# A change to a kernel

A Trainium2 kernel in raw Bass. Each change is traced through the code before it is run; then its result is given, and at the end why.

## The inputs

From the reference program:

~~~python
D_MODEL = 1024
BATCH = 1
SEQ = 512
DEPTH = 1
EPS = 1e-6
ROPE_THETA = 500000.0
ROT_FRAC = 4
GLA_HEADS = 4
GLA_DK = 64
GLA_DV = 128
GLA_GATE_RANK = 16
GLA_TAU = 16.0
GLA_CHUNK = 64
DSA_HEADS = 8
DSA_HD = 64
IDX_HEADS = 8
IDX_DIM = 64
DSA_TOPK_MAX = 256
Q_BLOCK = 128
N_GROUPS = 4
EXPERTS_PER_GROUP = 8
N_EXPERTS = N_GROUPS * EXPERTS_PER_GROUP
EXPERT_TOPK = 2
D_EXPERT = D_MODEL // 4
N_BRANCHES = 2
N_MOD = 6
GLA_QK = GLA_HEADS * GLA_DK
GLA_V = GLA_HEADS * GLA_DV
DSA_W = DSA_HEADS * DSA_HD
IDX_Q = IDX_HEADS * IDX_DIM
SPLIT_SIZES = (GLA_QK, GLA_QK, GLA_V, GLA_V, GLA_GATE_RANK,
               DSA_W, DSA_W, DSA_W, IDX_Q, IDX_DIM, IDX_HEADS,
               N_BRANCHES * D_MODEL)
D_IN = sum(SPLIT_SIZES)
kernel_name = "hybrid_gla_dsa_hmoe_block"
_drawn_inputs = setup_inputs
def setup_inputs(seed: int = 0) -> dict:
    key = jax.random.key(seed)
    ks = jax.random.split(key, 32)
    D = D_MODEL
    def nrm(k, shape, scale):
        return jax.random.normal(k, shape, jnp.float32) * scale
    def gain(k, n):
        return 1.0 + 0.02 * jax.random.normal(k, (DEPTH, n), jnp.float32)
    return {
        "x": nrm(ks[0], (BATCH, SEQ, D), 1.0),
        "c": nrm(ks[1], (BATCH, D), 1.0),
        "positions": jnp.broadcast_to(jnp.arange(SEQ, dtype=jnp.int32), (BATCH, SEQ)),
        "w_ada": nrm(ks[2], (DEPTH, D, N_MOD * D), 0.2 * D ** -0.5),
        "b_ada": nrm(ks[3], (DEPTH, N_MOD * D), 0.02),
        "g_pre_mix": gain(ks[4], D),
        "g_post_mix": gain(ks[5], D),
        "g_pre_ffn": gain(ks[6], D),
        "g_post_ffn": gain(ks[7], D),
        "w_in": nrm(ks[8], (DEPTH, D, D_IN), D ** -0.5),
        "w_gla_a2": nrm(ks[9], (DEPTH, GLA_GATE_RANK, GLA_QK), GLA_GATE_RANK ** -0.5),
        "b_gla_a": nrm(ks[10], (DEPTH, GLA_QK), 0.1),
        "g_gla_out": gain(ks[11], GLA_DV),
        "g_idx_k": gain(ks[12], IDX_DIM),
        "w_proj_gla": nrm(ks[13], (DEPTH, GLA_V, D), GLA_V ** -0.5),
        "w_proj_dsa": nrm(ks[14], (DEPTH, DSA_W, D), DSA_W ** -0.5),
        "w_out": nrm(ks[15], (DEPTH, D, D), D ** -0.5),
        "w_router_g": nrm(ks[16], (DEPTH, D, N_GROUPS), D ** -0.5),
        "b_router_g": nrm(ks[17], (DEPTH, N_GROUPS), 0.01),
        "w_router_e": nrm(ks[18], (DEPTH, D, N_EXPERTS), D ** -0.5),
        "b_router_e": nrm(ks[19], (DEPTH, N_EXPERTS), 0.01),
        "w_e_gate": nrm(ks[20], (DEPTH, N_EXPERTS, D, D_EXPERT), D ** -0.5),
        "w_e_up": nrm(ks[21], (DEPTH, N_EXPERTS, D, D_EXPERT), D ** -0.5),
        "w_e_down": nrm(ks[22], (DEPTH, N_EXPERTS, D_EXPERT, D), D_EXPERT ** -0.5),
    }
def setup_inputs(seed=0):
    import zlib
    import numpy as np
    out = dict(_drawn_inputs(seed))
    spreads = {}
    factors = {'g_pre_mix': 4.93,
     'g_post_mix': 8.0,
     'g_pre_ffn': 2.994,
     'g_post_ffn': 8.0,
     'b_gla_a': 5.221,
     'g_gla_out': 7.908,
     'g_idx_k': 6.909,
     'b_router_g': 5.991,
     'b_router_e': 5.545}
    for name, (base, spread) in spreads.items():
        noise = np.random.default_rng([zlib.crc32(name.encode()), seed]).standard_normal(out[name].shape)
        drawn = base * np.exp(spread * noise) if base else spread * noise
        out[name] = __import__('jax').numpy.asarray(drawn.astype(out[name].dtype))
    for name, factor in factors.items():
        out[name] = (out[name] * factor).astype(out[name].dtype)
    return out
~~~

## The kernel

This version passes the check below. Parts that the changes do not touch are left out, as marked.

~~~python
from contextlib import ExitStack
import numpy as np
import concourse.bass as bass
from concourse import mybir
ALU = mybir.AluOpType
ACT = mybir.ActivationFunctionType
F32 = mybir.dt.float32
F32R = mybir.dt.float32r
BF16 = mybir.dt.bfloat16
I32 = mybir.dt.int32
U32 = mybir.dt.uint32
AX = mybir.AxisListType
P = 128
D = 1024
SEQ = 512
TT = SEQ // P
# ... lines 17 to 61 left out
def layer(nc, x, c, positions, w_ada, b_ada, g_pre_mix, g_post_mix, g_pre_ffn, g_post_ffn, w_in,
# ... lines 63 to 77 left out
    with ExitStack() as ctx:
        place = {}
        def sb(name, shape, dt=F32):
            place[name] = (nc.sbuf_base + 31) // 32 * 32
            return ctx.enter_context(nc.sbuf_tensor(name, shape, dt))
        def rounded(name, n):
            return nc.alloc_sbuf_tensor_at(name + "_r", [P, n], F32R, offset=place[name])
        def sem(name):
            return ctx.enter_context(nc.semaphore(name))
        arena = sb("arena", [P, 4 * WELEM])
        yc = arena[:, 4 * 4096:6 * 4096].rearrange("p (t w n) -> p t w n", t=TT, w=2)
# ... lines 89 to 114 left out
        yb = sig_mem[:, 0:2048].rearrange("p (b n) -> p b n", b=2)
# ... lines 116 to 119 left out
        last_hot = sig_mem[:, 3584:4096].rearrange("p (t n) -> p t n", t=TT)
# ... lines 121 to 132 left out
        gfb = gla_mem[:, 2048:3072]
# ... lines 134 to 162 left out
        st = sb("st", [P, 64])
# ... lines 164 to 177 left out
        rt = rtmp_mem[:, 0:64].rearrange("p (a t) -> p a t", t=TT)
# ... lines 179 to 204 left out
        home = {key: ((0, 1), (3, 2))[n % 2] for n, key in enumerate(split_order)}
# ... lines 206 to 210 left out
        split_at = {key: 4 * n for n, key in enumerate(["h"] + split_order[:8] + ["g", "q"] + split_order[8:])}
# ... lines 212 to 251 left out
        names = ["A0", "A1", "S0", "S1", "T0", "T1", "O", "G"]
        ps, bank = {}, {}
        for n in names:
            ps[n] = ctx.enter_context(nc.psum_tensor("ps" + n, [P, 512], F32))
            bank[n] = Bank(sem(n + "_full"), sem(n + "_free"))
        ld_x = [sem(f"ld_x{t}") for t in range(TT)]
        ld_vec, ld_rows, ld_pos = (sem(n) for n in ("ld_vec", "ld_rows", "ld_pos"))
        ld_small, ld_rt = sem("ld_small"), sem("ld_rt")
        ring_in = [sem(f"ring_in{i}") for i in range(4)]
        ring_out = sem("ring_out")
        const_ready = sem("const_ready")
        vT_ready, rowb_ready, c_ready = sem("vT_ready"), sem("rowb_ready"), sem("c_ready")
        ss_ready, rs_ready, xn_ready = sem("ss_ready"), sem("rs_ready"), sem("xn_ready")
        hraw, h_ready = sem("hraw"), sem("h_ready")
        mrow_ready = sem("mrow_ready")
        sin_in, sin_out, rope_ready = sem("sin_in"), sem("sin_out"), sem("rope_ready")
        stage_in, stage_roped = sem("stage_in"), sem("stage_roped")
        ikw_in, ki_ready, wi_ready = sem("ikw_in"), sem("ki_ready"), sem("wi_ready")
        qiT_ready, kiT_ready, qT_ready, kT_ready, val_ready = (sem(n) for n in ("qiT_ready", "kiT_ready", "qT_ready", "kT_ready", "val_ready"))
        gaT_ready, z_in, zexp_ready, b_ready = (sem(n) for n in ("gaT_ready", "z_in", "zexp_ready", "b_ready"))
        relu_ready, relu_used = sem("relu_ready"), sem("relu_used")
        s_masked, p_exp, p_ready = (sem(n) for n in ("s_masked", "p_exp", "p_ready"))
        pT_ready, ob_ready = [sem("pT_ready0"), sem("pT_ready1")], sem("ob_ready")
        gqk_ready, gv_ready, gs_in, gs_ready = (sem(n) for n in ("gqk_ready", "gv_ready", "gs_in", "gs_ready"))
        ex_in, ex_exp, ex_ready = (sem(n) for n in ("ex_in", "ex_exp", "ex_ready"))
        kN_ready, sc_ready, state_ready, oss_ready, oms_ready, osq_ready, oan_ready, oa_ready = (
            sem(n) for n in ("kN_ready", "sc_ready", "state_ready", "oss_ready", "oms_ready", "osq_ready", "oan_ready", "oa_ready"))
        sig_ready, mix_ready = sem("sig_ready"), sem("mix_ready")
        mixT_ready = [sem("mixT_act"), sem("mixT_dve")]
        h2T_ready = [sem("h2T_dve"), sem("h2T_act")]
        h2g_ready = [sem("h2g_dve"), sem("h2g_act")]
        gd_ready = sem("gd_ready")
        ld_xr = [sem("ld_xr0"), sem("ld_xr1")]
        rss_ready, rms_ready, rsq_ready, x1_ready, xss_ready, xms_ready, xsq_ready, xn2_ready = (
            sem(n) for n in ("rss_ready", "rms_ready", "rsq_ready", "x1_ready", "xss_ready", "xms_ready", "xsq_ready", "xn2_ready"))
        xr_ready = sem("xr_ready")
        out_order = [(0, 0), (0, 1), (1, 0), (1, 1), (2, 0), (3, 0), (2, 1), (3, 1)]
        xn2_stored = [sem("xn2_stored0"), sem("xn2_stored1")]
        ge_in, ge_out, em_ready, pos_ready = (sem(n) for n in ("ge_in", "ge_out", "em_ready", "pos_ready"))
        slot_ready, ada_out, spread_rows = sem("slot_ready"), sem("ada_out"), sem("spread_rows")
        ada_in = [sem("ada_in0"), sem("ada_in1"), sem("ada_in2")]
        we_in, wd_in = [sem(f"we_in{z}") for z in range(3)], [sem(f"wd_in{z}") for z in range(3)]
        mod_stored, ld_ffn = sem("mod_stored"), sem("ld_ffn")
        xg_in = [sem("xg_in0"), sem("xg_in1")]
        idx_set, silu_ready, act_ready, actT_ready, yb_ready = (
            sem(n) for n in ("idx_set", "silu_ready", "act_ready", "actT_ready", "yb_ready"))
        y_stored, yb_act = [sem("y_stored0"), sem("y_stored1")], sem("yb_act")
        yc_in = [sem(f"yc_in{t}") for t in range(TT)]
        fw_ready, fss_ready, fms_ready, fsq_ready, fin_ready, out_done = (
            sem(n) for n in ("fw_ready", "fss_ready", "fms_ready", "fsq_ready", "fin_ready", "out_done"))
        dstep, pstep, h2m_ready, xg_clear = (sem(n) for n in ("dstep", "pstep", "h2m_ready", "xg_clear"))
        c32_ready, lnv_ready, lnq_ready = (sem(n) for n in ("c32_ready", "lnv_ready", "lnq_ready"))
        we_last = [sem("we_last0"), sem("we_last1")]
# ... lines 305 to 311 stand in the diff
        items = [("ada", 0, q) for q in range(4)]
        items += [("in", O_IQ), ("in", O_DK), ("in", O_DQ), ("in", O_DV), ("in", O_GQ), ("in", O_GG), ("in", O_GV)]
        items += [("in", O_BG), ("in", O_BG + D), ("proj", 0), ("in", O_BG + 512), ("in", O_BG + D + 512), ("proj", 1)]
        items += [("out", 0), ("out", 1)]
        item_at = {it: n for n, it in enumerate(items)}
        def slot_of(it):
            if it in splits:
                return splits[it][0]
            return area[ada_spot[it[2]] if it[0] == "ada" else 2]
        def ring_wait(eng, it):
            n = item_at[it]
            extra = sum(1 for m, o in enumerate(items[:n + 1]) if m % 4 == n % 4 and o[0] == "proj")
            eng.wait_ge(ring_in[n % 4], 16 * (n // 4 + 1 + extra))
        def filled(eng, turn, name=None):
            name = name or where[turn]
            eng.wait_ge(bank[name].full, bank[name].at[turn] + 1)
            return ps[name], bank[name].free
        @block.tensor
        def _(pe):
            def take(name, turn):
                n = bank[name].turn(turn)
                if n:
                    pe.wait_ge(bank[name].free, n)
                return ps[name]
            flip = {"T": 0, "A": 0}
            def take_next(kind, turn):
                name = f"{kind}{flip[kind] % 2}"
                flip[kind] += 1
                where[turn] = name
                return take(name, turn), bank[name].full
            pe.wait_ge(const_ready, 1)
            pe.wait_ge(ld_vec, 16 * 7)
            t, full = take_next("T", "vec")
            nc.tensor.transpose(t[:, 0:90], vrows[:, :], ident[0:90, 0:90]).then_inc(full, 1)
            pe.wait_ge(const_ready, 2)
            pe.wait_ge(ld_rows, 16 * 4)
            g = take("G", "rows")
            nc.tensor.matmul(g[:, 0:228], ones[0:1, :], rows[:, :], start=True, stop=True).then_inc(bank["G"].full, 1)
            for k in range(KD):
                t, full = take_next("T", ("x", k))
                for tt in range(TT):
                    if k == 0:
                        pe.wait_ge(xn_ready, tt + 1)
                    last = nc.tensor.transpose(t[:, tt * P:(tt + 1) * P], x_in[:, tt, k * P:(k + 1) * P], ident[:, :])
                last.then_inc(full, 1)
            def ada(grp):
                if grp == 0:
                    pe.wait_ge(c32_ready, 1)
                a, full = take_next("A", ("ada", grp))
                for k in range(KD):
                    it = ("ada", grp, k // 2)
                    if k % 2 == 0:
                        ring_wait(pe, it)
# ... lines 365 to 590 left out
            def gate_rows(dg, tag, names):
                for n, name in enumerate(names):
                    g = take(name, (tag, n))
                    nc.tensor.matmul(g[:, :], ones[:, :], dg[:, n * 512:(n + 1) * 512], start=True, stop=True).then_inc(bank[name].full, 1)
            def branches(n, cb):
                split_wait(("proj", n))
                w = parts(("proj", n), KD)
                for b, key in enumerate(("g", "q")):
# ... lines 599 to 619 left out
            def x1_turn(tt):
                for half in range(2):
                    pe.wait_ge(x1_ready, 2 * tt + half + 1)
                    t, full = take_next("T", ("x1", tt, half))
                    for q in range(4):
                        k = 4 * half + q
# ... lines 626 to 643 left out
            def out_first():
                a = [take_next("A", ("out", 0, n)) for n in range(2)]
                for part in range(2):
                    for n in range(2):
                        split_wait(("out", n))
                        w = parts(("out", n), KD)
                        for k in range(4 * part, 4 * part + 4):
# ... lines 651 to 653 left out
                        if part:
# ... lines 655 to 688 left out
            def slots(tt):
                s = take("S1", "slots") if tt == 0 else ps["S1"]
# ... lines 691 to 703 left out
            def first_rows(tt):
                pe.wait_ge(hot_ready, tt + 1)
                for half in range(2):
                    t = take(f"T{half}", "first_rows") if tt == 0 else ps[f"T{half}"]
                    for q in range(4):
                        last = nc.tensor.matmul(t[:, q * P:(q + 1) * P], x1(tt)[:, (4 * half + q) * P:(4 * half + q + 1) * P], first_hot[:, tt, :], start=(tt == 0 and q == 0), stop=(tt == TT - 1 and q == 3))
                    if tt == TT - 1:
                        last.then_inc(bank[f"T{half}"].full, 1)
# ... lines 712 to 739 left out
            def turn_rows(j, b, loads):
                pe.wait_ge(xg_in[b], 16 * (loads + 1))
                for half in range(2):
                    name = f"T{half}"
                    pe.wait_ge(bank[name].free, base[name] + j)
                    for q in range(4):
                        k = 4 * half + q
                        last = nc.tensor.transpose(ps[name][:, q * P:(q + 1) * P], xg[:, b, k * P:(k + 1) * P], ident[:, :])
                    last.then_inc(bank[name].full, 1)
            def gate_up_product(j, b, z, loads, g, g_turn, half_pair=None):
                pe.wait_ge(bank[g].free, base[g] + g_turn)
                pe.wait_ge(we_in[z], 16 * 4 * (loads + 1))
                for k in range(KD):
# ... lines 753 to 755 left out
                    for q, w in enumerate(gu_sets[z]):
                        gu = w.rearrange("p (g k f) -> p g k f", g=2, k=KD)[:, :, k, :]
                        last = nc.tensor.matmul(ps[g][64 * q:64 * q + 64, :].rearrange("p (g f) -> p g f", g=2), h2g[:, b, k, 64 * q:64 * q + 64], gu,
                                                start=(k == 0), stop=(k == KD - 1))
                last.then_inc(bank[g].full, 1)
            def turn_last_hot():
                pe.wait_ge(hot_ready, TT + 1)
                s = take("S1", "last_hot")
                for tt in range(TT):
                    last = nc.tensor.transpose(s[:, tt * P:(tt + 1) * P], last_hot[:, tt, :], ident[:, :])
                last.then_inc(bank["S1"].full, 1)
            def turn_act(j, b):
                pe.wait_ge(act_ready, j + 1)
                pe.wait_ge(bank["O"].free, base["O"] + j)
                for q in range(2):
                    last = nc.tensor.transpose(ps["O"][:, q * P:(q + 1) * P], aact[:, b, q * P:(q + 1) * P], ident[:, :])
                last.then_inc(bank["O"].full, 1)
            def down_product(j, b, z, loads):
                pe.wait_ge(actT_ready, j + 1)
                pe.wait_ge(wd_in[z], 16 * 2 * (loads + 1))
                for n in range(2):
                    name = f"A{n}"
                    pe.wait_ge(bank[name].free, base[name] + j)
                    for kf in range(2):
                        for q in range(2):
                            last = nc.tensor.matmul(ps[name][64 * q:64 * q + 64, :], actT[:, b, kf, 64 * q:64 * q + 64],
                                                    down_sets[z][q][:, D * kf + 512 * n:D * kf + 512 * (n + 1)], start=(kf == 0), stop=(kf == 1))
                    last.then_inc(bank[name].full, 1)
            for j in range(NPAIR):
                gate_up_product(j, j % 2, j % 3, j // 3, MOE_G[j % 2], j // 2, j - (NPAIR - 2) if j >= NPAIR - 2 else None)
                if j == 0:
                    all_ranks()
                if j == 2:
                    more_slots()
                if j == NPAIR - 1:
                    pe.wait_ge(slot_ready, 2)
                    n_ov = pe.value_load(ovi[0:1, NOV:NOV + 1], min_val=0, max_val=NOV // 2)
                if 0 < j <= OWN_DOWN:
                    turn_act(j - 1, (j - 1) % 2)
                if j < NPAIR - 1:
                    turn_rows(j + 1, (j + 1) % 2, j // 2)
                if 0 < j <= OWN_DOWN:
                    down_product(j - 1, (j - 1) % 2, (j - 1) % 3, (j - 1) // 3)
                if j == 4:
                    turn_last_hot()
                if j >= OWN_DOWN:
                    turn_act(j, j % 2)
                    down_product(j, j % 2, j % 3, j // 3)
            with pe.If(n_ov > 0):
                with pe.Fori(0, n_ov) as v:
                    turn_rows(NPAIR + v, 0, NPAIR // 2 - 1 + v)
                    gate_up_product(NPAIR + v, 0, 1, OV_LOADS + v, "G", NPAIR // 2 + v)
                    turn_act(NPAIR + v, 0)
                    down_product(NPAIR + v, 0, 1, OV_LOADS + v)
            def last_part(tt):
                for half, (name, turns) in enumerate(sum_banks[tt]):
                    if name == "S1":
                        take("S1", "sum")
                    else:
# ... lines 815 to 832 stand in the diff
        @block.sync
        def _(sp):
            for tt in range(TT):
                sp.dma_start(x_in[:, tt, :], x_v[:, tt, :]).then_inc(ld_x[tt], 16)
            vecs = (g_pre_mix, g_pre_ffn, g_post_mix, g_post_ffn)
            for n, v in enumerate(vecs):
                sp.dma_start(vrows[8 * n:8 * n + 8, :], v[0].rearrange("(k p) -> k p", p=P)).then_inc(ld_vec, 16)
            sp.dma_start(vrows[32:34, :], b_gla_a[0].rearrange("(k p) -> k p", p=P)).then_inc(ld_vec, 16)
            sp.dma_start(vrows[34:42, :], c[0].rearrange("(k p) -> k p", p=P)).then_inc(ld_vec, 16)
            sp.dma_start(vrows[42:90, :], b_ada[0].rearrange("(k p) -> k p", p=P)).then_inc(ld_vec, 16)
            def load(n):
                it = items[n]
                if n >= 4:
                    sp.wait_ge(ring_out, {4: 1, 5: 2, 6: 3, 18: 15}.get(n, n - 1))
                dst, s = slot_of(it), ring_in[n % 4]
                if it[0] == "ada":
                    grp, q = it[1:]
                    sp.dma_start(dst.rearrange("p (k n) -> p k n", k=2), ada_v[:, 2 * q:2 * q + 2, grp * 2048:(grp + 1) * 2048]).then_inc(s, 16)
                elif it[0] == "in":
                    sp.dma_start(dst.rearrange("p (k n) -> p k n", k=KD), win_v[:, :, it[1]:it[1] + 512]).then_inc(s, 16)
                elif it[0] == "proj":
                    w = dst.rearrange("p (b k n) -> p b k n", b=2, k=4)
                    for b, src in enumerate((pg_v, pd_v)):
                        sp.dma_start(w[:, b, :, :], src[:, :, it[1] * 512:(it[1] + 1) * 512]).then_inc(s, 16)
                else:
                    sp.dma_start(dst.rearrange("p (k n) -> p k n", k=KD), wo_v[:, :, it[1] * 512:(it[1] + 1) * 512]).then_inc(s, 16)
            for n in range(4):
                load(n)
            load(4)
            load(5)
            sp.dma_start(w_small[:, :, 0:RANK], win_v[:, :, O_GA:O_GA + RANK]).then_inc(ld_small, 16)
            sp.dma_start(w_small[:, :, RANK:NS], win_v[:, :, O_IK:O_IK + 72]).then_inc(ld_small, 16)
            sp.dma_start(a2[:, :], w_gla_a2[0]).then_inc(ld_small, 16)
            def ada_load(m):
                if m == 2:
                    sp.wait_ge(h_ready, KD)
                if m >= 3:
                    sp.wait_ge(ada_out, m - 2)
                sp.dma_start(adab[m % 3], ada_v[:, m % KD, (1 + m // KD) * 2048:(2 + m // KD) * 2048]).then_inc(ada_in[m % 3], 16)
            for n in list(range(6, 17)) + [18, 17]:
                if n == 6:
                    for m in range(6):
                        ada_load(m)
                if n == 7:
                    for m in range(6, 2 * KD):
                        ada_load(m)
                load(n)
                if n == 8:
                    sp.dma_start(w_rt[:, :, 0:GROUPS], w_router_g[0].rearrange("(k p) n -> p k n", p=P)).then_inc(ld_rt, 16)
                    sp.dma_start(w_rt[:, :, GROUPS:], w_router_e[0].rearrange("(k p) n -> p k n", p=P)).then_inc(ld_rt, 16)
            def gate_up(z, q, e):
                for n, src in enumerate((weg_v, weu_v)):
                    dst = gu_sets[z][q][:, 2048 * n:2048 * (n + 1)]
                    sp.dma_start(dst, src[bass.ds(e, 1), :, :].rearrange("a p n -> p (a n)")).then_inc(we_in[z], 16)
            def first_gate_up(q):
                for n, src in enumerate((w_e_gate, w_e_up)):
# ... lines 889 to 926 left out
            for j in range(NPAIR - 2, NPAIR):
                z = j % 3
                sp.wait_ge(bank[MOE_G[(j - 3) % 2]].full, moe_base[MOE_G[(j - 3) % 2]] + (j - 3) // 2 + 1)
                for half in range(2):
                    part = slice(1024 * half, 1024 * (half + 1))
                    for q in range(2):
                        for n, src in enumerate((weg_v, weu_v)):
                            sp.dma_start(gu_sets[z][q][:, 2048 * n:2048 * (n + 1)][:, part], src[2 * j + q][:, part]).then_inc(we_last[j - (NPAIR - 2)] if half else we_in[z], 16)
# ... lines 935 to 946 left out
            for tt in range(TT):
                sp.dma_start(yc[:, tt, :, :], y_v[tt]).then_inc(yc_in[tt], 16)
# ... lines 949 to 951 left out
            for half in range(2):
                part = slice(512 * half, 512 * (half + 1))
                sp.wait_ge(fin_ready, TT + half)
                sp.dma_start(out_v[:, TT - 1, part], x1(TT - 1)[:, part]).then_inc(out_done, 16)
            sp.wait_ge(out_done, 16 * (TT + 1))
        @block.gpsimd
        def _(pool):
            def step(ins):
                pstep_n[0] += 1
                ins.then_inc(pstep, 1)
                pool.wait_ge(pstep, pstep_n[0])
# ... lines 963 to 1009 left out
            for n, src in enumerate((g_pre_ffn[0], b_ada[0, 3 * D:4 * D], b_ada[0, 4 * D:5 * D], mod_dram[0], mod_dram[1])):
# ... lines 1011 to 1051 left out
            def scatter(column, b):
                pool.indirect_dma_start(out=y_dram, out_offset=bass.IndirectOffsetOnAxis(ap=column, axis=0), in_=yb[:, b, :], in_offset=None,
# ... lines 1054 to 1082 left out
        def _(act):
            scratch = kv[:, 0:D]
            for tt in range(TT):
                act.wait_ge(ld_x[tt], 16)
                nc.scalar.activation(scratch[:, 0:D], x_in[:, tt, :], ACT.Square, accum_out=st[:, tt:tt + 1]).then_inc(ss_ready, 1)
# ... lines 1088 to 1112 left out
            def split_hi(key, q=None):
                src, _, hi = splits[key]
                part = slice(None) if q is None else slice(1024 * q, 1024 * (q + 1))
                nc.scalar.copy(hi[:, part], src[:, part]).then_inc(hi_ready, 4 if q is None else 1)
# ... lines 1117 to 1209 left out
            def sigmoid(half, ab, tt):
                turn = (("in", O_BG + ab * D + 512 * half), tt)
                if half:
                    act.wait_ge(mix_ready, tt + 1)
                simple(turn, sig[:, ab, tt, :], sig_ready, half * 2 * TT + ab * TT + tt + 1, func=ACT.Sigmoid)
# ... lines 1215 to 1223 left out
            def gla_squares(ch):
                for h in range(GLA_H):
                    o, _ = filled(act, ("o", ch), "GO"[h % 2])
                    r = h // 2
                    nc.scalar.activation(gscr, o[:, r * P:(r + 1) * P], ACT.Square, accum_out=st[:, 16 + h:17 + h]).then_inc(oss_ready, 1)
# ... lines 1229 to 1231 left out
            for u in range(NU + 1):
# ... lines 1233 to 1239 left out
                if u < NU:
                    for hh in range(2):
                        act.wait_ge(s_masked, 2 * u + hh + 1)
                        z = 4 * (u % 2)
                        nc.scalar.activation(prob[:, u % 2, hh, 0:n], prob[:, u % 2, hh, 0:n], ACT.Exp, bias=sm[:, hh, z:z + 1],
                                             scale=-1.0, accum_out=sm[:, hh, z + 2:z + 3]).then_inc(p_exp, 1)
# ... lines 1246 to 1298 left out
            for ab, key in enumerate((("in", O_BG + D + 512), ("proj", 1))):
# ... lines 1300 to 1309 left out
            def out_squares(tt, n):
                a, _ = filled(act, ("out", tt, n))
                nc.scalar.activation(scratch[:, 0:512], a[:, :], ACT.Square, accum_out=st[:, 29:30] if n else st[:, 56 + tt:57 + tt]).then_inc(rss_ready, 1)
# ... lines 1313 to 1316 left out
            def squares(tt):
# ... lines 1318 to 1320 left out
                nc.scalar.activation(scratch[:, 0:D], x1(tt), ACT.Square, accum_out=st[:, 33:34]).then_inc(xss_ready, 1)
                act.wait_ge(xss_ready, tt + 1)
            def turned(tt):
                if tt >= 2:
                    filled(act, ("lg", tt - 2), "G")
                for half in range(2) if tt == TT - 1 else (1,):
                    t, free = filled(act, ("x1", tt, half))
                    nc.scalar.copy(h2T[:, tt % 2, 4 * half:4 * half + 4, :], t[:, :].rearrange("p (k n) -> p k n", k=4)).then_inc(h2T_ready[half], 1)
                    act.wait_ge(h2T_ready[half], tt + 1)
# ... lines 1330 to 1373 left out
            def gate_copy():
                filled(act, "slots", "S1")
                act.wait_ge(hot_ready, TT)
                for n in range(2):
                    g, free = filled(act, ("gf", n), f"A{n}")
                    nc.scalar.copy(gfb[:, n * 512:(n + 1) * 512], g[:, :]).then_inc(free, 1)
            def rows_taken(j, b, scale=scale2, shift=shift2):
                act.wait_ge(bank["T1"].full, moe_base["T1"] + j + 1)
                for q in range(4):
                    shifted(h2g[:, b, 4 + q, :], ps["T1"][:, q * P:(q + 1) * P], 4 + q, h2g_ready[1], scale, shift)
                act.wait_ge(h2g_ready[1], 4 * j + 4)
                act.sem_inc(bank["T1"].free, 1)
            def gate_silu(j, b, g, g_turn):
                act.wait_ge(bank[g].full, moe_base[g] + g_turn + 1)
                nc.scalar.activation(gact[:, b, :], ps[g][:, 0:DE], ACT.Silu).then_inc(silu_ready, 1)
            def act_taken(j, b):
                act.wait_ge(bank["O"].full, moe_base["O"] + j + 1)
                nc.scalar.copy(actT[:, b, :, :], ps["O"][:, 0:DE].rearrange("p (k n) -> p k n", k=2)).then_inc(actT_ready, 1)
                act.wait_ge(actT_ready, j + 1)
                act.sem_inc(bank["O"].free, 1)
            def y_right(j, b, stores):
                act.wait_ge(bank["A1"].full, moe_base["A1"] + j + 1)
                if stores is not None:
                    act.wait_ge(y_stored[b], 16 * stores)
                nc.scalar.copy(yb[:, b, 512:1024], ps["A1"][:, :]).then_inc(yb_act, 1)
                act.wait_ge(yb_act, j + 1)
                act.sem_inc(bank["A1"].free, 1)
            rows_taken(0, 0, scale_n, shift_n)
            act.wait_ge(ge_in, 1)
            nc.scalar.activation(gp[:, :, 0:GROUPS], gp[:, :, 0:GROUPS], ACT.Exp)
            nc.scalar.activation(rt[:, 4, :], rt[:, 3, :], ACT.Exp).then_inc(ge_out, 1)
            for j in range(NPAIR):
                if j:
                    rows_taken(j, j % 2)
                if j == 2:
                    act.wait_ge(yb_ready, 1)
                if 2 <= j <= OWN_DOWN + 1:
                    y_right(j - 2, j % 2, (j - 1) // 2 if j >= 3 else None)
                if j > OWN_DOWN:
                    y_right(j - 1, (j - 1) % 2, j // 2)
                if j == NPAIR - 1:
                    n_ov = act.value_load(ovi[0:1, NOV:NOV + 1], min_val=0, max_val=NOV // 2)
                gate_silu(j, j % 2, MOE_G[j % 2], j // 2)
                if j == 0:
                    gate_copy()
                if 0 < j <= OWN_DOWN:
                    act_taken(j - 1, (j - 1) % 2)
                if j >= OWN_DOWN:
                    act_taken(j, j % 2)
            y_right(NPAIR - 1, 1, NPAIR // 2)
            with act.If(n_ov > 0):
                with act.Fori(0, n_ov) as v:
                    rows_taken(NPAIR + v, 0)
                    gate_silu(NPAIR + v, 0, "G", NPAIR // 2 + v)
                    act_taken(NPAIR + v, 0)
                    y_right(NPAIR + v, 0, NPAIR // 2 + v)
            scratch2 = stage_mem[:, 0:D]
            def first_choice(tt):
# ... lines 1432 to 1441 stand in the diff
                    nc.scalar.activation(scratch2[:, 512 * half:512 * (half + 1)], ps[name][:, :], ACT.Square, accum_out=st[:, n:n + 1]).then_inc(fms_ready, 1)
            def rooted(tt):
# ... lines 1444 to 1458 stand in the diff
            def step(ins):
                dn[0] += 1
                ins.then_inc(dstep, 1)
                dve.wait_ge(dstep, dn[0])
            V = nc.vector
            def rsqrt_in(dst, src, n):
                return V.tensor_scalar(dst, src, 1.0 / n, EPS, ALU.mult, ALU.add)
            t, free = filled(dve, "vec")
            V.tensor_copy(vT[:, :], t[:, 0:90]).then_inc(vT_ready, 1)
            dve.wait_ge(vT_ready, 1)
            dve.sem_inc(free, 1)
            dve.wait_ge(ld_pos, 16)
            step(V.tensor_copy(posf[:, :], posi[:, :]))
            for j in range(HALF):
                freq = float(np.power(np.float32(THETA), np.float32(-j * 2.0 / ROT)))
                V.tensor_scalar(rope[:, 0, :, j], posf[:, :], freq, None, ALU.mult).then_inc(sin_in, 1)
            dve.wait_ge(sin_in, HALF)
            magic = 1.5 * 2 ** 23
            step(V.tensor_scalar(rope[:, 1, :, :], rope[:, 0, :, :], 1 / (2 * np.pi), magic, ALU.mult, ALU.add))
            step(V.tensor_scalar(rope[:, 1, :, :], rope[:, 1, :, :], magic, None, ALU.subtract))
            rest = 2 * np.pi
            for bits in (2 ** 8, 2 ** 18, None):
                part = round(rest * bits) / bits if bits else rest
                rest -= part
                step(V.scalar_tensor_tensor(rope[:, 0, :, :], rope[:, 1, :, :], -part, rope[:, 0, :, :], ALU.mult, ALU.add))
            V.tensor_scalar(rope[:, 0, :, :], rope[:, 0, :, :], 3.1415925, -3.1415925, ALU.min, ALU.max).then_inc(sin_in, 1)
            dve.wait_ge(ss_ready, TT)
            rsqrt_in(st[:, 4:8], st[:, 0:4], D).then_inc(rs_ready, 1)
            dve.wait_ge(ss_ready, TT + 1)
            step(V.reciprocal(st[:, 12:16], st[:, 8:12]))
            for tt in range(TT):
                V.tensor_scalar(x_in[:, tt, :], x_in[:, tt, :], st[:, 12 + tt:13 + tt], None, ALU.mult).then_inc(xn_ready, 1)
            dve.wait_ge(c_ready, 1)
            V.tensor_tensor(c32[:, :, :], vT[:, 34:42].unsqueeze(2).broadcast_to([P, KD, 32]), cs[:, :].unsqueeze(2).broadcast_to([P, KD, 32]), ALU.mult).then_inc(c32_ready, 1)
            dve.wait_ge(sin_out, 2)
            step(V.tensor_tensor(rope[:, 1, :, :], rope[:, 2, :, :], rope[:, 2, :, :], ALU.mult))
            step(V.tensor_scalar(rope[:, 2, :, :], rope[:, 1, :, :], -2.0, 1.0, ALU.mult, ALU.add))
            step(V.tensor_scalar(nsin[:, :, :], rope[:, 3, :, :], -1.0, None, ALU.mult))
            dve.sem_inc(rope_ready, 1)
            g, free = filled(dve, "rows", "G")
            V.tensor_copy(rowb[:, :], g[:, 0:228]).then_inc(rowb_ready, 1)
            dve.wait_ge(rowb_ready, 1)
            dve.sem_inc(free, 1)
            for k in range(1, KD, 2):
                t, free = filled(dve, ("x", k))
                step(V.tensor_copy(hT[:, k, :], t[:, :]))
                dve.sem_inc(free, 1)
            def mod_take(grp):
                t, free = filled(dve, ("mod", grp))
                step(V.tensor_tensor(modT[:, grp, :].rearrange("p (j q) -> p j q", q=4), t[:, :].rearrange("p (q j r) -> p j q r", q=4, j=4)[:, :, :, 0],
                                     vT[:, 42 + 16 * grp:58 + 16 * grp].rearrange("p (j q) -> p j q", q=4), ALU.add))
                dve.sem_inc(free, 1)
# ... lines 1511 to 1516 left out
            def split_lo(key, q=None):
                src, lo, hi = splits[key]
                part = slice(None) if q is None else slice(1024 * q, 1024 * (q + 1))
                dve.wait_ge(hi_ready, split_at[key] + (4 if q is None else q + 1))
                V.tensor_tensor(lo[:, part], src[:, part], hi[:, part], ALU.subtract).then_inc(lo_ready, 4 if q is None else 1)
# ... lines 1522 to 1570 left out
            def some(n):
                for _ in range(n):
# ... lines 1573 to 1575 left out
            for n in range(3 * PAIRS):
# ... lines 1577 to 1601 left out
                if n == 8:
                    dve.wait_ge(zexp_ready, 2)
                    for r in range(2):
                        step(V.scalar_tensor_tensor(zz[:, 3, r, :], zz[:, 0, r, :], 0.0, zz[:, 2, r, :], ALU.min, ALU.subtract))
                        for ch in range(TT):
                            cut = slice(ch * P, (ch + 1) * P)
# ... lines 1608 to 1652 left out
            def gla_norm(ch):
# ... lines 1654 to 1660 left out
                for h in range(GLA_H):
                    name, r = "GO"[h % 2], h // 2
                    V.scalar_tensor_tensor(oan[:, h * P:(h + 1) * P], ps[name][:, r * P:(r + 1) * P], st[:, 36 + h:37 + h],
# ... lines 1664 to 1672 left out
            for u in range(NU + 1):
# ... lines 1674 to 1679 left out
                if u < TT * PAIRS:
                    for hh in range(2):
# ... lines 1682 to 1685 left out
                        V.tensor_tensor_reduce(out=prob[:, u % 2, hh, 0:w], in0=s[:, 0:w], in1=hidden, scale=-HD ** -0.5, scalar=3e38,
                                               op0=ALU.add, op1=ALU.min, accum_out=sm[:, hh, z:z + 1]).then_inc(s_masked, 1)
# ... lines 1688 to 1723 left out
            def gate_take(tag, dst):
                for n, name in enumerate(("G", "O")):
# ... lines 1726 to 1773 left out
            def residual(tt):
# ... lines 1775 to 1777 left out
                for n in range(2):
                    part = slice(n * 512, (n + 1) * 512)
                    V.scalar_tensor_tensor(x1(tt)[:, part], x1(tt)[:, part], st[:, 32:33], xres[:, tt % 2, part], ALU.mult, ALU.add).then_inc(x1_ready, 1)
# ... lines 1781 to 1873 left out
            step(V.tensor_tensor(rt[:, 3, :], etop[:, :, 1], etop[:, :, 0], ALU.subtract))
# ... lines 1875 to 1910 left out
            def more_experts():
# ... lines 1912 to 1914 left out
                step(V.memset(yb[:, 1, :], 0.0))
                dve.sem_inc(slot_ready, 1)
            def choice_weights():
                dve.wait_ge(ge_out, 1)
                step(V.tensor_reduce(rt[:, 7, :], gp[:, :, 0:GROUPS], AX.X, ALU.add))
                step(V.tensor_scalar(rt[:, 8, :], rt[:, 4, :], 1.0, None, ALU.add))
                step(V.tensor_tensor(rt[:, 7, :], rt[:, 7, :], rt[:, 8, :], ALU.mult))
                step(V.reciprocal(rt[:, 9, :], rt[:, 7, :]))
                step(V.tensor_tensor(rt[:, 10, :], rt[:, 9, :], rt[:, 4, :], ALU.mult))
            def last_slots():
                for tt in range(TT):
                    for w in range(2):
                        part = last_hot[:, tt, :] if w == 0 else last_two
                        step(V.tensor_scalar(part, iota_lo[:, :], last_pos[:, w, tt:tt + 1], rt[:, 9 + w, tt:tt + 1], ALU.is_equal, ALU.mult))
                    step(V.tensor_tensor(last_hot[:, tt, :], last_hot[:, tt, :], last_two, ALU.add))
                dve.sem_inc(hot_ready, 1)
            def last_turned():
                s, free = filled(dve, "last_hot", "S1")
                step(V.tensor_copy(last_hot[:, :, :], s[:, :].rearrange("p (t n) -> p t n", t=TT)))
                dve.sem_inc(free, 1)
            def rows_taken(j, b, scale=scale2, shift=shift2):
                dve.wait_ge(bank["T0"].full, moe_base["T0"] + j + 1)
                for q in range(4):
                    shifted(h2g[:, b, q, :], ps["T0"][:, q * P:(q + 1) * P], q, h2g_ready[0], scale, shift)
                dve.wait_ge(h2g_ready[0], 4 * j + 4)
                dve.sem_inc(bank["T0"].free, 1)
            def gated(j, b, g, g_turn):
                dve.wait_ge(silu_ready, j + 1)
                dve.wait_ge(bank[g].full, moe_base[g] + g_turn + 1)
                V.tensor_tensor(aact[:, b, :].rearrange("p (k q) -> p q k", k=2), gact[:, b, :].rearrange("p (q k) -> p q k", k=2),
                                ps[g][:, DE:2 * DE].rearrange("p (q k) -> p q k", k=2), ALU.mult).then_inc(act_ready, 1)
                dve.wait_ge(act_ready, j + 1)
                dve.sem_inc(bank[g].free, 1)
            def y_left(j, b, stores):
                dve.wait_ge(bank["A0"].full, moe_base["A0"] + j + 1)
                if stores is not None:
                    dve.wait_ge(y_stored[b], 16 * stores)
                V.tensor_copy(yb[:, b, 0:512], ps["A0"][:, :]).then_inc(yb_ready, 1)
                dve.wait_ge(yb_ready, j + 1)
                dve.sem_inc(bank["A0"].free, 1)
            rows_taken(0, 0, scale_n, shift_n)
            for j in range(3):
                if j:
                    rows_taken(j, j % 2)
                if j < 2:
                    gated(j, j, MOE_G[j], 0)
            more_positions()
            for j in range(2, NPAIR):
                if j > 2:
                    rows_taken(j, j % 2)
                if j <= OWN_DOWN + 1:
                    y_left(j - 2, j % 2, (j - 1) // 2 if j >= 3 else None)
                if j > OWN_DOWN:
                    y_left(j - 1, (j - 1) % 2, j // 2)
                if j == NPAIR - 1:
                    n_ov = dve.value_load(ovi[0:1, NOV:NOV + 1], min_val=0, max_val=NOV // 2)
                gated(j, j % 2, MOE_G[j % 2], j // 2)
                if j == 2:
                    more_experts()
                    choice_weights()
                if j == 3:
                    last_slots()
                if j == 5:
                    last_turned()
            y_left(NPAIR - 1, 1, NPAIR // 2)
            with dve.If(n_ov > 0):
                with dve.Fori(0, n_ov) as v:
                    rows_taken(NPAIR + v, 0)
                    gated(NPAIR + v, 0, "G", NPAIR // 2 + v)
# ... lines 1984 to 2009 stand in the diff
                step(V.reciprocal(st[:, 12 + tt:13 + tt], st[:, 8 + tt:9 + tt]))
# ... lines 2011 to 2026 stand in the diff
        "w_e_gate", "w_e_up", "w_e_down"]
_OUTS = [((1, SEQ, D), "float32")]
def kernel(**inputs):
    import numpy as _np
    import concourse.bacc as _bacc
    from concourse import mybir as _mybir
    from concourse.bass_utils import run_bass_kernel_spmd as _run
    nc = _bacc.Bacc("TRN2", target_bir_lowering=False, num_devices=1)
    arrays, args = {}, []
    for name in _INS:
        a = _np.ascontiguousarray(inputs[name])
        arrays[f"in_{name}_dram"] = a
        args.append(nc.dram_tensor(f"in_{name}_dram", a.shape, _mybir.dt.from_np(a.dtype), kind="ExternalInput").ap())
    for i, (shape, dtype) in enumerate(_OUTS):
        dt = _mybir.dt.from_np(_np.dtype(dtype))
        args.append(nc.dram_tensor(f"out_{i}_dram", shape, dt, kind="ExternalOutput").ap())
    layer(nc, *args)
    r = _run(nc, [arrays], core_ids=[0])
    got = tuple(r.results[0][f"out_{i}_dram"] for i in range(len(_OUTS)))
    return got[0]
~~~

## The check

Each version is built for the chip and then run in the instruction-level simulator with its race detector on. The run must end, and the outputs must be finite and agree with the reference within bounds. A version can fail by a data race, a semaphore race, a deadlock, NaN or inf, wrong values, a read of memory that it has not written, or a refusal by the build. The simulator fills memory that was never written with NaN and refuses most reads of bytes that still belong to an earlier tile.

## Change 1, to the kernel above

~~~diff
--- before.py
+++ after.py
@@ -305,7 +305,7 @@
         fsq_in, ex_sub = sem("fsq_in"), sem("ex_sub")
         hot_ready = sem("hot_ready")
         hi_ready, lo_ready = sem("hi_ready"), sem("lo_ready")
-        sum_ready, sum_full = sem("sum_ready"), sem("sum_full")
+        sum_full = sem("sum_full")
         where, moe_base = {}, {}
         sum_banks = ((("T0", NPAIR), ("T1", NPAIR)), (("S1", None), ("G", NPAIR // 2)), (("O", NPAIR), ("S0", NPAIR // 2)), (("A0", NPAIR), ("A1", NPAIR)))
         block = ctx.enter_context(nc.Block())
@@ -815,18 +815,17 @@
                         pe.wait_ge(bank[name].free, base[name] + turns + (0 if name == "S0" else n_ov))
                     if half:
                         pe.wait_ge(yb_act, NPAIR)
-                    last = nc.tensor.matmul(ps[name][:, :], last_hot[:, tt, :], yb[:, 1, 512 * half:512 * (half + 1)], start=True, stop=(tt == 0))
-                if tt == 0:
-                    last.then_inc(sum_full, 1)
+                    nc.tensor.matmul(ps[name][:, :], last_hot[:, tt, :], yb[:, 1, 512 * half:512 * (half + 1)], start=True, stop=False)
             def other_part(tt):
                 pe.wait_ge(fss_ready, tt + 1)
                 for half, (name, _) in enumerate(sum_banks[tt]):
                     last = nc.tensor.matmul(ps[name][:, :], ident[:, :], yc[:, tt, 0, 512 * half:512 * (half + 1)], start=False, stop=True)
                 last.then_inc(sum_full, 1)
             pe.wait_ge(yb_ready, NPAIR)
-            for tt in range(3):
+            for tt in range(2):
                 last_part(tt)
-            other_part(1)
+                other_part(tt)
+            last_part(2)
             last_part(3)
             other_part(2)
             other_part(3)
@@ -1432,10 +1431,6 @@
                 act.wait_ge(yc_in[tt], 16)
                 nc.scalar.activation(yc[:, tt, 0, :], yc[:, tt, 0, :], ACT.Copy, scale=rt[:, 9, tt:tt + 1]).then_inc(fw_ready, 1)
             def square(tt):
-                if tt == 0:
-                    act.wait_ge(sum_ready, 1)
-                    nc.scalar.activation(scratch2, yc[:, tt, 0, :], ACT.Square, accum_out=st[:, tt:tt + 1]).then_inc(fms_ready, 1)
-                    return
                 act.wait_ge(sum_full, tt + 1)
                 for half, (name, _) in enumerate(sum_banks[tt]):
                     n = tt + 20 * half
@@ -1444,15 +1439,11 @@
                 act.wait_ge(fsq_in, tt + 1)
                 nc.scalar.activation(st[:, 8 + tt:9 + tt], st[:, 4 + tt:5 + tt], ACT.Sqrt).then_inc(fsq_ready, 1)
             nc.scalar.activation(st[:, 44:45], st[:, 34:35], ACT.Sqrt)
-            first_choice(0)
-            first_choice(1)
-            square(0)
-            first_choice(2)
-            rooted(0)
-            first_choice(3)
-            for tt in range(1, TT):
+            for tt in range(TT):
                 square(tt)
                 rooted(tt)
+                if tt < 2:
+                    first_choice(tt + 2)
         @block.vector
         def _(dve):
             dn = [0]
@@ -1984,26 +1975,19 @@
                     y_left(NPAIR + v, 0, NPAIR // 2 + v)
             def both_choices(tt):
                 y = yc[:, tt, :, :]
-                dve.wait_ge(fw_ready, tt + 1)
+                if tt < 2:
+                    dve.wait_ge(yc_in[tt], 16)
+                    step(V.tensor_scalar(y[:, 0, :], y[:, 0, :], rt[:, 9, tt:tt + 1], None, ALU.mult))
+                else:
+                    dve.wait_ge(fw_ready, tt - 1)
                 V.scalar_tensor_tensor(y[:, 0, :], y[:, 1, :], rt[:, 10, tt:tt + 1], y[:, 0, :], ALU.mult, ALU.add).then_inc(fss_ready, 1)
-            def add_last(tt):
-                dve.wait_ge(fss_ready, tt + 1)
-                dve.wait_ge(sum_full, tt + 1)
+            def scaled(tt):
                 for half, (name, _) in enumerate(sum_banks[tt]):
-                    y = yc[:, tt, 0, 512 * half:512 * (half + 1)]
-                    step(V.tensor_tensor(y, ps[name][:, :], y, ALU.add))
-                dve.sem_inc(sum_ready, 1)
-            def scaled(tt):
-                if tt == 0:
-                    step(V.tensor_tensor(yc[:, tt, 1, :], yc[:, tt, 0, :], gfb, ALU.mult))
-                else:
-                    for half, (name, _) in enumerate(sum_banks[tt]):
-                        part = slice(512 * half, 512 * (half + 1))
-                        step(V.tensor_tensor(yc[:, tt, 1, part], ps[name][:, :], gfb[:, part], ALU.mult))
+                    part = slice(512 * half, 512 * (half + 1))
+                    dve.wait_ge(fms_ready, 2 * tt + half + 1)
+                    step(V.tensor_tensor(yc[:, tt, 1, part], ps[name][:, :], gfb[:, part], ALU.mult))
             def root(tt):
-                dve.wait_ge(fms_ready, 2 * tt + 1)
-                if tt:
-                    step(V.tensor_tensor(st[:, tt:tt + 1], st[:, tt:tt + 1], st[:, 20 + tt:21 + tt], ALU.add))
+                step(V.tensor_tensor(st[:, tt:tt + 1], st[:, tt:tt + 1], st[:, 20 + tt:21 + tt], ALU.add))
                 rsqrt_in(st[:, 4 + tt:5 + tt], st[:, tt:tt + 1], D).then_inc(fsq_in, 1)
             def final(tt):
                 dve.wait_ge(fsq_ready, tt + 1)
@@ -2011,16 +1995,12 @@
                 for part in (slice(0, D),) if tt < TT - 1 else (slice(0, 512), slice(512, D)):
                     V.scalar_tensor_tensor(x1(tt)[:, part], yc[:, tt, 1, part], st[:, 12 + tt:13 + tt], x1(tt)[:, part], ALU.mult, ALU.add).then_inc(fin_ready, 1)
             both_choices(0)
-            add_last(0)
             both_choices(1)
-            scaled(0)
-            both_choices(2)
-            root(0)
-            final(0)
-            both_choices(3)
-            for tt in range(1, TT):
+            for tt in range(TT):
+                scaled(tt)
                 root(tt)
-                scaled(tt)
+                if tt < 2:
+                    both_choices(tt + 2)
                 final(tt)
 _INS = ["x", "c", "positions", "w_ada", "b_ada", "g_pre_mix", "g_post_mix", "g_pre_ffn", "g_post_ffn", "w_in", "w_gla_a2", "b_gla_a",
         "g_gla_out", "g_idx_k", "w_proj_gla", "w_proj_dsa", "w_out", "w_router_g", "b_router_g", "w_router_e", "b_router_e",
~~~

### Trace

1. The hunks, in order.
- Semaphores: `sum_ready` is removed.
- PE `last_part`: every tile's matmul becomes `start=True, stop=False`, and the tt 0 increment of `sum_full` goes.
- PE order: last 0, other 0, last 1, other 1, last 2, last 3, other 2, other 3. Banks: T0/T1, S1/G, O/S0, A0/A1.
- ACT `square`: the tt 0 branch goes. Tile 0 squares T0 and T1 into `st[:, 0]` and `st[:, 20]`.
- ACT order: square, rooted, then `first_choice(tt + 2)` for tt 0 and 1.
- DVE `both_choices`: tiles 0 and 1 are scaled on DVE after `yc_in[tt]`. Tiles 2 and 3 wait `fw_ready >= tt - 1`.
- DVE `add_last` is removed, `scaled` waits `fms_ready >= 2*tt + half + 1`, and `root` loses its wait and always adds `st[:, 20 + tt]`.
- DVE order: both 0, both 1, then per tile scaled, root, both(tt + 2), final.

2. Counts, old against new.
- `sum_full`: four increments, from other 0 to 3, in tile order. ACT waits for 1, 2, 3, 4. The Trainium skill, page "TensorE: Matmul & The Clock Gate", says matmuls start and end in program order, so the increment on the half 1 matmul covers half 0 and each count has one meaning.
- `fms_ready`: before 1 + 2·3 = 7, now 8. `scaled` waits for 1, 2 at tt 0, for 3, 4 at tt 1 and for 7, 8 at tt 3. These match the squares half by half.
- `fw_ready`: ACT alone gives 1 (tile 2) and 2 (tile 3). DVE waits `tt - 1` = 1 and 2.
- `fss_ready`: 1 to 4 in tile order, waited for by `other_part` as `tt + 1`.
- `fsq_in`, `fsq_ready`: one per tile, unchanged.
- `sum_ready` had one increment (`add_last`) and one wait (`square(0)`), and both are removed.

3. Can the new orders lock?
- DVE both 0 and both 1 need only the loads, so fss reaches 2.
- PE runs last 0, other 0 (sum 1), last 1, other 1 (sum 2), last 2 and last 3, then waits for fss 3.
- ACT square 0 gives fms 2. DVE scaled 0 and root 0 give fsq_in 1. ACT rooted 0 gives fsq_ready 1, and first_choice 2 gives fw 1.
- DVE both 2 gives fss 3, then final 0 runs. PE other 2 gives sum 3.
- Trip 1: square 1 gives fms 4, root 1 gives fsq_in 2, rooted 1 runs, first_choice 3 gives fw 2, both 3 gives fss 4, and PE gives sum 4.
- Trips 2 and 3 need from PE only counts already reached.

PE now waits for fss 1 before last 1. That needs `yc_in[0]`, which follows the scatters of `yb`. The SP lines before those loads are left out. The old PE code already blocked on fss 2 before `last_part(3)`, and last 1 and last 2 increment nothing. The `take("S1", "sum")` and the other free waits depend on expert-loop work that precedes the tail on DVE and ACT. Every wait is met.

4. Do the PSUM groups survive? Each of the eight banks gets one `start=True` matmul over all 512 columns and 128 partitions, then one `start=False, stop=True` matmul. T0 and T1 are taken after `bank[name].free >= base + NPAIR + n_ov`. No other first matmul lands in those banks between last 0 and other 0, so the written-bits stay set and the identity product adds `yc[:, 0, 0, :]`. This is the sum `add_last` formed on DVE.

5. Do ACT and DVE meet on a bank? The Trainium skill, page "PSUM — Partial Sum Buffer", warns that two engines collide on one bank even when both only read. DVE reads T0 after fms 1, when ACT's square of T0 is complete and ACT is on T1. DVE reads T1 after fms 2. The PE writes to both banks ended before sum 1, which ACT waited for, so the chain PE → ACT → DVE orders them. PE touches no bank after its `other_part`. The wait in `scaled` closes this for all four tiles.

6. The new `tensor_scalar` on `y[:, 0, :]`.
- Operands: SBUF in place with a `[P, 1]` fp32 pointer, legal on DVE.
- `rt[:, 9]` is written by `step(V.reciprocal(rt[:, 9, :], ...))` in `choice_weights`, earlier on DVE.
- `yc[:, tt]` is written by one DMA on `yc_in[tt]`. The removed `first_choice(0)` and `(1)` carried that wait, and DVE now holds it, which also covers `y[:, 1, :]`.
- The `step` orders the write before the following `scalar_tensor_tensor`.
- PE reads `yc[:, tt, 0]` after fss `tt + 1`.

The product equals the old ACT Copy with `scale=rt[:, 9, tt]`.

7. Does `scaled(0)` overwrite `yc[:, 0, 1]` too early? Its reader is both 0, which increments fss 1. PE waits for fss 1 and gives sum 1, ACT gives fms 1, and DVE waits for that. The chain orders read before write. `gfb` comes from `gate_copy` earlier on ACT, whose later increments DVE has waited for through the expert loop.

8. `root` without its wait. It reads `st[:, tt]` and `st[:, 20 + tt]`, and `scaled(tt)` directly before it waited for `2*tt + 2`, which covers both squares. `st[:, 20]` is a new read, written by square 0 with n = 0 + 20·1 = 20. The printed earlier users of `st` take columns 0 to 19, 29, 32, 33, 36 to 39 and 56 to 59. Any other use of column 20 is in lines left out. The add is in a `step`, so `rsqrt_in` reads a finished value. ACT reads `st[:, 4 + tt]` after `fsq_in`, and `final` reads `st[:, 8 + tt]` after `fsq_ready`.

9. ACT writes to `scratch2`. Nothing in the tail reads it, so among the squares only write after write matters. The two halves of one square are disjoint. Square 1 rewrites the columns of square 0. Between them `rooted(0)` waits for fsq_in 1, which DVE raises after waiting for fms 2, so square 0 is complete. The same holds up to tile 3.

10. ACT neighbours at the head of the tail. The warm-up Sqrt into `st[:, 44]` is now followed by square 0 after `sum_full >= 1`, and they share no bytes. Do the writes to `st[:, 0]`, `st[:, 20]` and `scratch2` lose an ordering with the two removed `yc_in` waits? `sum_full >= 1` follows fss 1, which follows `yc_in[0]` and all earlier stepped DVE work. The removed `sum_ready` wait is replaced by an equivalent chain.

11. `first_choice(2)` writes `yc[:, 2, 0]` after `yc_in[2]`, and DVE reads it after fw 1. `fin_ready` still counts 1, 2, 3, then 4 and 5 for the halves of tile 3, matching SP's `TT + half`.

12. Weighing. Counts agree, the waits form no cycle, each bank has one open group, and tile 0 computes the same sum by another route. The riskiest new access is DVE's read of T0 and T1 beside ACT's squares, closed by `dve.wait_ge(fms_ready, 2 * tt + half + 1)`. Next comes the read of `st[:, 20]`, closed by the same wait at value 2. The remaining doubt lies in the unprinted SP lines. The forecast is a pass.

Verdict before the run: it passes the check (chance of passing: 88 in 100).

### Result

The version passed the check.

## Why change 1 passed

A near version failed with a data race:

~~~text
PsumBankConflict: PSUM bank conflict (core 0): Activation READ(psT0) and the earlier DVE READ(psT0) both use PSUM bank 4, partitions 0-31, and nothing orders them: the earlier instruction is DVE instruction #796 and engine Activation is only synchronized with DVE instructions through #793.
Prior Instruction I-7752 : DVE TensorTensor wait:S[sum_full]>=1 out=[dt.float32@arena_set+17408:[[24576, 128], [1, 512]]] in=[dt.float32@psT0_set:[[512, 128], [1, 512]], dt.float32@gla_mem_set+2048:[[3072, 128], [1, 512]]] op=AluOpType.mult  update:S[dstep]++1
[cut]
~~~

From that version to this one:

~~~diff
--- before.py
+++ after.py
@@ -1983,11 +1983,9 @@
                 V.scalar_tensor_tensor(y[:, 0, :], y[:, 1, :], rt[:, 10, tt:tt + 1], y[:, 0, :], ALU.mult, ALU.add).then_inc(fss_ready, 1)
             def scaled(tt):
-                dve.wait_ge(fss_ready, tt + 1)
-                dve.wait_ge(sum_full, tt + 1)
                 for half, (name, _) in enumerate(sum_banks[tt]):
                     part = slice(512 * half, 512 * (half + 1))
+                    dve.wait_ge(fms_ready, 2 * tt + half + 1)
                     step(V.tensor_tensor(yc[:, tt, 1, part], ps[name][:, :], gfb[:, part], ALU.mult))
             def root(tt):
-                dve.wait_ge(fms_ready, 2 * tt + 2)
                 step(V.tensor_tensor(st[:, tt:tt + 1], st[:, tt:tt + 1], st[:, 20 + tt:21 + tt], ALU.add))
                 rsqrt_in(st[:, 4 + tt:5 + tt], st[:, tt:tt + 1], D).then_inc(fsq_in, 1)
~~~

The easiest place to break was in the tail's PSUM banks. ACT `square` and DVE `scaled` both read `ps[name]`, and tile 0 now joins them on T0 and T1.

The deciding rule comes from the Trainium skill, page "PSUM — Partial Sum Buffer": two engines must not use the same bank and quadrant at once, even when both only read. The message agrees.

`dve.wait_ge(fms_ready, 2 * tt + half + 1)` keeps it right. Each Square increments `fms_ready` once, so DVE reads T0 at 1 and T1 at 2, each after ACT's read of that bank completes.

In the near version `scaled` waited on `fss_ready` and `sum_full`. ACT's `square` waits on that same `sum_full` count, so both engines were released together, ordered after PE but not against each other. The message names I-7752, a DVE multiply with `wait:S[sum_full]>=1` that reads psT0 with `gla_mem_set+2048` (`gfb`): `scaled(0)`, half 0. The message names the Activation read of psT0 but its instruction line is cut; it is likely the half 0 Square of `square(0)`. The near version's `fms_ready` wait stood in `root`, which this version's loop runs after `scaled`, too late for the bank.

The kernel before the change ran `root(tt)`, with its `fms_ready` wait, before `scaled(tt)` for tiles 1 to 3, and tile 0's `scaled` read SBUF.

Neither version was run on a chip.

The trace in hindsight. Step 5 decided it: it cited the collision between two readers and closed it with the `fms_ready` wait in `scaled`, the line the near version lacked there.

Step 8 is false in "take columns 0 to 19, 29, 32, 33, 36 to 39 and 56 to 59": the printed warm-up Sqrt also reads `st[:, 34:35]` and writes `st[:, 44:45]`. Column 20 is unaffected.

Step 3 rested on left-out SP lines, step 8 on left-out uses of column 20, and step 4 on the unprinted `NPAIR` and `base`. The simulator run settles these doubts for these inputs: no deadlock, no race on `st[:, 20]`, and correct sums.

To carry over. When a change makes ScalarE and VectorE both read one PSUM bank, check that one waits on the other's completion count for that bank; both waiting on the matmul's semaphore leaves them unordered. When calls are reordered, as `scaled` and `root` were, check that the wait moves to whichever call now touches the bank first.
